# A change to a kernel

A Trainium2 kernel in raw Bass. Each change is traced through the code before it is run; then its result is given, and at the end why.

## The inputs

From the reference program:

~~~python
D_MODEL = 1024
BATCH = 1
SEQ = 256
DEPTH = 1
HG_HEADS = 4
HG_KEY_DIM = 128
HG_VAL_DIM = 128
HG_CHUNK = 64
HG_QK_W = HG_HEADS * HG_KEY_DIM
HG_V_W = HG_HEADS * HG_VAL_DIM
ATT_Q_HEADS = 8
ATT_KV_HEADS = 2
ATT_HEAD_DIM = 64
ATT_GROUP = ATT_Q_HEADS // ATT_KV_HEADS
ATT_Q_W = ATT_Q_HEADS * ATT_HEAD_DIM
ATT_KV_W = ATT_KV_HEADS * ATT_HEAD_DIM
WINDOW = 128
ATT_BLOCK = 128
ROPE_THETA = 500000.0
ROPE_DIM = ATT_HEAD_DIM // 4
N_EXPERTS = 32
TOP_K = 4
D_EXPERT = D_MODEL
SWIGLU_ALPHA = 1.702
SWIGLU_LIMIT = 7.0
MOE_BLOCK = 128
EPS = 1e-6
IN_WIDTHS = (HG_QK_W, HG_QK_W, HG_V_W, HG_V_W, ATT_Q_W, ATT_KV_W, ATT_KV_W, D_MODEL, D_MODEL)
IN_WIDTH = HG_QK_W * 2 + HG_V_W * 2 + ATT_Q_W + ATT_KV_W * 2 + D_MODEL * 2
SB_HEADS = 8
SB_HEAD_DIM = 64
SB_WIDTH = SB_HEADS * SB_HEAD_DIM
Q_BLOCK = 128
CONV_GROUPS = 8
CONV_GROUP_DIM = 64
CONV_WIDTH = CONV_GROUPS * CONV_GROUP_DIM
CONV_KSIZE = 3
N_BRANCHES = 2
N_GROUPS = 4
EXPERTS_PER_GROUP = 8
TOP_K_IN_GROUP = 2
def setup_inputs(seed=0):
    out = dict(first_inputs(seed))
    for name, value in second_inputs(seed + 1).items():
        if name != "x":
            out[name + "_2"] = value
    return out
def setup_inputs(seed=0):
    import zlib
    import numpy as np
    out = dict(_drawn_inputs(seed))
    spreads = {}
    factors = {'norm1_gain': 3.552,
     'lower_bound_logits': 4.565,
     'hg_norm_gain': 3.014,
     'q_norm_gain': 8.0,
     'k_norm_gain': 8.0,
     'attn_sinks': 30.616,
     'b_router': 17.082,
     'b_up': 31.144,
     'b_down': 37.063,
     'q_norm_g_2': 4.111,
     'k_norm_g_2': 3.646,
     'b_router_group_2': 16.838,
     'b_router_expert_2': 17.361,
     'norm2_gain': 4.813,
     'norm_ffn_g_2': 2.684}
    for name, (base, spread) in spreads.items():
        noise = np.random.default_rng([zlib.crc32(name.encode()), seed]).standard_normal(out[name].shape)
        drawn = base * np.exp(spread * noise) if base else spread * noise
        out[name] = __import__('jax').numpy.asarray(drawn.astype(out[name].dtype))
    for name, factor in factors.items():
        out[name] = (out[name] * factor).astype(out[name].dtype)
    return out
~~~

## The kernel

This version passes the check below. Parts that the changes do not touch are left out, as marked.

~~~python
import numpy as np
import concourse.bass as bass
from concourse import mybir
from contextlib import ExitStack
F32 = mybir.dt.float32
F32R = mybir.dt.float32r
I32 = mybir.dt.int32
U32 = mybir.dt.uint32
ALU = mybir.AluOpType
ACT = mybir.ActivationFunctionType
AX = mybir.AxisListType.X
P = 128
SEQ, D = 256, 1024
TT, KD = SEQ // P, D // P
EPS = 1e-6
NSLOT, SLOTW = 6, 4096
CH, SUB = 64, 16
EXP_CAP = 80.0
HH, AH, KVH, HD = 4, 8, 2, 64
NE, CAP, CAP2 = 32, 64, 32
EXTRA, EXTRA2 = SEQ // CAP - 1, SEQ // CAP2 - 1
NQ = NE // 4
# ... lines 23 to 55 left out
A1MAP = dict(h=(0, 8), acc=(8, 8), g1=(16, 4), a2=(20, 4), sh2=(24, 4), g2=(28, 4), gain=(32, 4),
             q=(0, 4), k=(4, 4), b=(8, 4), v=(12, 4), tmp=(16, 4), reset=(16, 4), qt=(20, 4), oT=(20, 4), vv=(24, 1),
             st=(24, 2), kt=(26, 10), kdT=(26, 4), o=(30, 4), qk=(36, 6), pT1=(36, 4), gates=(42, 16), s=(58, 12),
             attT=(58, 4), gs=(62, 4), rt=(66, 3), qkT=(70, 6), pT0=(70, 8), state=(70, 6))
MMAP = dict(h=(0, 8), acc=(8, 8), gain=(32, 4), xg=(42, 4), glu=(46, 2), lin=(48, 2), sg=(50, 2), act=(52, 2), aT=(54, 2),
            ye=(56, 4), swT=(60, 1), selS=(61, 1), selW=(62, 1), bup=(63, 4), braw=(67, 4), gT=(40, 1), selB=(41, 0.5),
            expert=(41.5, 0.25), g2h=(58, 2), bdown=(71, 4), rt=(75, 3))
M2MAP = dict(xg=(8, 4), ye=(12, 4), x0=(20, 16), glu=(36, 1), sg=(37, 1), act=(38, 1), aT=(39, 1), swT=(40, 1), selS=(41, 1),
             x1=(42, 16), x2=(58, 16), selW=(74, 1))
A2MAP = dict(h=(0, 8), qkT=(0, 8), v=(8, 4), attT=(12, 4), qk=(16, 8), z=(16, 12), sp=(28, 12), gates=(42, 16),
             tmp=(58, 4), cu=(62, 4.125), cb=(66.125, 4), cv=(70.125, 4), gain=(16, 4))
# ... lines 67 to 79 left out
def program(nc, t, out):
    ctx = ExitStack()
    with ctx:
# ... lines 83 to 85 left out
        def S(name):
            if name not in sems:
                sems[name] = ctx.enter_context(nc.semaphore(name))
            return sems[name]
# ... lines 90 to 96 left out
        hT, hT_r = sb_twice("hT", [P, KD, SEQ])
        modrow = sb("modrow", [P, 3, 512])
# ... lines 99 to 105 left out
        arena, arena_r = sb_twice("arena", [P, int(ARENA * KB)])
        PS = ctx.enter_context(nc.psum_tensor("PS", [P, 8, 512], F32))
# ... lines 108 to 110 left out
        def sm(name, n=None):
            a, w = SMALL[name]
            return small[:, a:a + (n or w)]
        def at(m, name, lo=0, n=None, mem=arena):
            a, w = m[name]
            a = int(a * KB) + lo
            return mem[:, a:a + (n if n else int(w * KB) - lo)]
        ident = C("ident")
# ... lines 119 to 121 left out
        gain = at(A1MAP, "gain")
# ... lines 123 to 126 left out
        A2 = at(A1MAP, "a2")
        SH2 = at(A1MAP, "sh2")
# ... lines 129 to 175 left out
        ROUNDS = big_rounds()
# ... lines 177 to 204 left out
        PIECES = []
# ... lines 206 to 287 left out
        def kt_view(i):
            lo = 8 * SUB * i * (i + 1)
            return at(A1MAP, "kt", lo, 256 * (i + 1)).rearrange("p (g j) -> p g j", g=16)
# ... lines 291 to 299 left out
        G, SL = rt_part(TT, NE + 4), rt_part(TT, NE + 4)
        M, LG = rt_part(TT, NE), rt_part(TT, 36)
# ... lines 302 to 309 left out
        xg2 = at(M2MAP, "xg")
        glu2, sg2, act2, aT2, swT2, selS2, selW2, ye2 = (at(M2MAP, n) for n in ("glu", "sg", "act", "aT", "swT", "selS", "selW", "ye"))
# ... lines 312 to 314 left out
        selS = at(MMAP, "selS")
# ... lines 316 to 321 left out
        def gate_sig(act, r, n, m):
# ... lines 323 to 329 stand in the diff
                act.wait_ge(S("x_ready"), 2 * (k - 2) + i + 1)
                if k == 3:
                    nc.scalar.activation(squares[:, 4 * i:4 * i + 4, :], x[:, i, :].rearrange("p (k n) -> p k n", k=4),
                                         ACT.Square, accum_out=sm("ss")[:, i:i + 1]).then_inc(S("squares"), 1)
                else:
                    for tile in range(TT):
                        a = 4 * i + 2 * tile
                        nc.scalar.activation(squares[:, a:a + 2, :],
# ... lines 338 to 349 stand in the diff
                                 PS[:, 0, :].rearrange("p (i q k) -> p i k q", i=2, k=2), ACT.Copy).then_inc(S(f"{X}_xgt"), 1)
            act.wait_ge(S(f"{X}_xgT_done"), g + 1)
            nc.scalar.activation(xg1, PS[:, 0, :], ACT.Copy).then_inc(S(f"{X}_xg"), 1)
        def moe1_act(act, X, it, last):
            act.wait_ge(S(f"{X}_glu"), it + 1)
            nc.scalar.activation(sg, glu, ACT.Sigmoid, scale=1.702).then_inc(S(f"{X}_sg"), 1)
# ... lines 356 to 363 stand in the diff
            if not last:
                moe2_act_gather(act, X, it + 1)
            for b in range(2):
                act.wait_ge(S(f"{X}_down_done"), 2 * it + b + 1)
                nc.scalar.activation(ye2[:, 512 * b:512 * (b + 1)], PS[:, b, :], ACT.Copy).then_inc(S(f"{X}_ye"), 1)
        def mm(o, w, m, first, last):
            return nc.tensor.matmul(o, w, m, start=first, stop=last)
        def keep_warm(n, bank):
            for _ in range(n):
# ... lines 373 to 389 stand in the diff
            mm(PS[:, 5, 64:96], C("ones"), M[:, 0, :], True, False)
            mm(PS[:, 5, 64:96], C("before"), M[:, 1, :], False, True)
            mm(PS[:, 5, 128:160], C("ones"), M[:, 0, :], True, False)
            mm(PS[:, 5, 128:160], C("ones"), M[:, 1, :], False, True).then_inc(S("positions"), 1)
        def moe1_gather(pe, X, g, sel):
            pe.wait_ge(S(f"{X}_sel"), sel)
# ... lines 396 to 399 left out
            last.then_inc(S(f"{X}_gath_done"), 1)
# ... lines 401 to 405 left out
        def moe1_bias(pe, X, sel):
            pe.wait_ge(S(f"{X}_sel"), sel)
            for b in range(2):
                mm(PS[:, 2 + b, :], selB, bup[:, 512 * b:512 * (b + 1)], True, False)
        def moe1_scatter(pe, X, it, by_tile=False):
# ... lines 411 to 420 left out
        def moe1_pe(pe, X, it, sel, arrived, first, last, meanwhile=None):
            pe.wait_ge(S(f"{X}_xg"), it + 1)
            for i in range(4):
                arrived(pe, i)
                w = moe1_dst(i)
                for kk in range(2):
                    c = 128 * (2 * (i % 2) + kk) + 64 * (i // 2)
                    for b in range(2):
                        for half in range(2):
                            n = half * 1024 + b * 512
                            mm_ = mm(PS[64 * half:64 * half + 64, 2 + b, :], xg1[:, c:c + CAP],
                                     w[:, kk, n:n + 512], False, i == 3 and kk == 1)
                mm_.then_inc(S(f"{X}_up_done"), 1)
            if not last:
                moe1_gather(pe, X, it + 1, sel + 2)
            if not first:
                moe1_scatter(pe, X, it - 1)
            elif meanwhile:
                meanwhile()
            pe.wait_ge(S(f"{X}_act"), it + 1)
            for i in range(4):
                mm_ = nc.tensor.transpose(PS[:, 1, i * P:(i + 1) * P], actb[:, i * P:(i + 1) * P], ident)
            mm_.then_inc(S(f"{X}_at_done"), 1)
            for i in range(TT):
                mm_ = nc.tensor.transpose(PS[:, 2, i * P:(i + 1) * P], selW[:, i * P:(i + 1) * P], ident)
            mm_.then_inc(S(f"{X}_swt_done"), 1)
            if not last:
                moe1_gather_T(pe, X, it + 1)
            pe.wait_ge(S(f"{X}_aT"), it + 1)
            for i in range(2):
                arrived(pe, 4 + i)
                w = moe1_dst(4 + i)
                for kk in range(4):
                    for dh in range(2):
                        c = kk * P + i * CAP
                        mm_ = mm(PS[64 * dh:64 * dh + 64, 1, :], aT[:, c:c + CAP], w[:, kk, dh * 512:(dh + 1) * 512],
                                 i == 0 and kk == 0, i == 1 and kk == 3)
                mm_.then_inc(S(f"{X}_down_done"), 1)
            if last:
                pe.wait_ge(S(f"{X}_swt"), it + 1)
                moe1_scatter(pe, X, it, True)
# ... lines 462 to 477 stand in the diff
            for i in range(2):
                if last and i == 1:
                    pe.wait_ge(S(f"{X}_added"), 2 * it + 2)
                    keep_warm(6, 7)
# ... lines 482 to 487 stand in the diff
                                               moe2_dst(where, 2 * i + j // 2)[:, 8 * (j % 2) + k, :],
                                               start=k == 0, stop=k == KD - 1, tile_position=(0, CAP2 * j))
# ... lines 490 to 503 stand in the diff
            arrived(pe, 5)
# ... lines 505 to 518 left out
        V = nc.vector
        def bc_mid(a, n):
            return a.rearrange("p (o w) -> p o w", o=1).broadcast_to([a.shape[0], n, a.shape[1]])
# ... lines 522 to 530 stand in the diff
            V.tensor_scalar(selB[:, 64:128], C("ones")[:, 0:64], expert[:, col], C("from_here")[:, 64:65], ALU.mult, ALU.mult)
            for i in range(TT):
                last = V.tensor_scalar(selW[:, i * P:(i + 1) * P].rearrange("p (a w) -> p a w", a=2), bc_mid(iota, 2),
# ... lines 534 to 540 stand in the diff
        def moe1_add(v, X, it, scat):
# ... lines 542 to 544 left out
        def moe1_dve(v, X, it, e, p, iota, first, last, meanwhile=None):
# ... lines 546 to 572 left out
            if last:
                v.wait_ge(S(f"{X}_added"), it + 1)
                for i in range(TT):
                    v.wait_ge(S(f"{X}_scat_tile"), TT * p + i + 1)
# ... lines 577 to 596 stand in the diff
            v.wait_ge(S(f"{X}_gu_done"), 2 * it + 2)
# ... lines 598 to 606 left out
        def _(sp):
# ... lines 608 to 745 left out
        def _(act):
# ... lines 747 to 835 left out
            A(bup, braw, ACT.Copy).then_inc(S("b_up_upper"), 1)
            for n in range(22, 25):
                split_upper(act, n)
            for n in range(2):
                act.wait_ge(S("merged"), n + 1)
# ... lines 841 to 848 stand in the diff
# ... lines 849 to 896 left out
            for g in range(2):
                act.wait_ge(S("sb_d"), g + 1)
                c = slice(1536 * g, 1536 * (g + 1))
                A(z[:, c], z[:, c], ACT.Exp).then_inc(S("sb_a"), 1)
# ... lines 901 to 904 left out
            for n in range(2):
                act.wait_ge(S("merged"), n + 3)
                A(hT_up[:, 4 * n:4 * n + 4, :], at(A2MAP, "gates", 1024 * n, 1024).rearrange("p (k t) -> p k t", k=4),
                  ACT.Copy).then_inc(S("merged_upper"), 1)
                if n == 0:
# ... lines 910 to 917 stand in the diff
# ... lines 918 to 933 left out
        def _(pe):
            aux = [0]
            def aux_bank():
                r = aux[0]
                aux[0] += 1
                if r >= 2:
                    pe.wait_ge(S("aux_free"), r - 1)
                return PS[:, 4 + r % 2, :]
# ... lines 942 to 1032 left out
            for r in range(3):
# ... lines 1034 to 1037 left out
                last.then_inc(S("aux_done"), 1)
# ... lines 1039 to 1042 left out
            pe.wait_ge(S("att_qkT"), 3)
# ... lines 1044 to 1059 stand in the diff
            ada(10)
            s = at(A1MAP, "s").rearrange("p (h n) -> p h n", h=AH)
            pe.wait_ge(S("att_p"), 1)
            for b in range(3):
                for r in range(2):
# ... lines 1065 to 1067 left out
                    last.then_inc(S("aux_done"), 1)
# ... lines 1069 to 1073 left out
            for r in range(2):
# ... lines 1075 to 1080 left out
                last.then_inc(S("aux_done"), 1)
# ... lines 1082 to 1093 stand in the diff
            kd = at(A1MAP, "b").rearrange("p (h t) -> p h t", h=HH)
            kdT = at(A1MAP, "kdT").rearrange("p (t h k) -> p t h k", t=TT, h=HH)
            vals = at(A1MAP, "v").rearrange("p (t h v) -> p t h v", t=TT, h=HH)
            for i in range(TT):
# ... lines 1098 to 1100 left out
                last.then_inc(S("aux_done"), 1)
            for c in range(3):
# ... lines 1103 to 1107 left out
                last.then_inc(S("aux_done"), 1)
            split_cols(8)
            st = at(A1MAP, "st").rearrange("p (h t i) -> p h t i", h=HH, t=TT)
            qb = at(A1MAP, "q").rearrange("p (h t) -> p h t", h=HH)
            states = at(A1MAP, "state").rearrange("p (c h v) -> p c h v", c=3, h=HH)
# ... lines 1113 to 1127 stand in the diff
                mm(aux_bank(), spread_row(j), modrow[:, b, :], True, True).then_inc(S("aux_done"), 1)
# ... lines 1129 to 1134 stand in the diff
                o = aux_bank()
# ... lines 1136 to 1138 left out
                last.then_inc(S("aux_done"), 1)
# ... lines 1140 to 1147 left out
            for j in range(2):
# ... lines 1149 to 1158 stand in the diff
            for i in range(TT):
                last = nc.tensor.transpose(PS[0:NE, 6, i * P:(i + 1) * P], G[:, i, 0:NE], ident)
# ... lines 1161 to 1167 stand in the diff
                pe.wait_ge(S("bdown_scaled"), 1)
# ... lines 1169 to 1172 left out
                last.then_inc(S("bias_rows"), 1)
            def arrival(e):
                def arrived(pe, i):
# ... lines 1176 to 1187 stand in the diff
                        def arrived(pe, i):
# ... lines 1189 to 1206 stand in the diff
                split_tokens(r + n)
# ... lines 1208 to 1210 left out
            qkT2 = at(A2MAP, "qkT").rearrange("p (b t) -> p b t", b=8)
            pe.wait_ge(S("sb_qk"), 1)
            for n in range(4):
                o = aux_bank()
                for j in range(2):
                    for i in range(TT):
                        last = nc.tensor.transpose(o[:, (2 * j + i) * P:(2 * j + i + 1) * P], qk2[:, i, 2 * n + j, :], ident)
# ... lines 1218 to 1228 stand in the diff
            for hh in range(8):
# ... lines 1230 to 1234 left out
                mm(o[:, 256:384], C("from_here"), spv[:, hh, 256:384], True, True).then_inc(S("aux_done"), 1)
# ... lines 1236 to 1240 left out
            for n in range(2):
# ... lines 1242 to 1248 left out
                last.then_inc(S("aux_done"), 1)
            split_cols(r + 11, cv_up, cv_low)
            pe.wait_ge(S("sb_oT"), 2)
            for n in range(2):
# ... lines 1253 to 1265 stand in the diff
                def arrived(pe, i):
# ... lines 1267 to 1276 stand in the diff
                        def arrived(pe, i):
# ... lines 1278 to 1287 stand in the diff
            def sig(ins, name):
                count[name] = count.get(name, 0) + 1
                ins.then_inc(S(name), 1)
                v.wait_ge(S(name), count[name])
            def L(ins):
                sig(ins, "v_step")
            def aux_bank():
                r = aux[0]
                aux[0] += 1
                v.wait_ge(S("aux_done"), r + 1)
                return PS[:, 4 + r % 2, :]
# ... lines 1299 to 1301 left out
            TS, TV, STT, CP = V.tensor_scalar, V.tensor_tensor, V.scalar_tensor_tensor, V.tensor_copy
# ... lines 1303 to 1362 left out
            v.wait_ge(S("hT_A"), 1)
# ... lines 1364 to 1372 stand in the diff
            vv = at(A1MAP, "vv").rearrange("p (t d) -> p t d", t=TT)
# ... lines 1374 to 1559 left out
            for j in range(2):
# ... lines 1561 to 1566 stand in the diff
                sig(TV(oT_low[:, 2 * r:2 * r + 2, :], o, oT_up[:, 2 * r:2 * r + 2, :], ALU.subtract), "hg_oT")
# ... lines 1568 to 1611 left out
            for j in range(2):
                c = slice(512 * j, 512 * (j + 1))
# ... lines 1614 to 1620 stand in the diff
                if name != "n3":
                    L(TV(ss[:, 0:2], ss[:, 0:2], ss[:, 2:4], ALU.add))
                sig(TS(ss[:, 0:2], ss[:, 0:2], 1.0 / D, EPS, ALU.mult, ALU.add), "mean_square")
# ... lines 1624 to 1636 stand in the diff
            for i in range(TT):
# ... lines 1638 to 1666 left out
            def largest_count(f, m):
                L(V.reduce_max(CMAX[:, 0:1], PS[:, 5, 128:160], axis=AX))
# ... lines 1669 to 1675 stand in the diff
            sig(CP(GT, PS[0:NE, 6, 0:256]), "gT_copy")
            more = v.value_load(flag[0:1, 0:1], min_val=0, max_val=SEQ)
            def bias_rows():
                v.wait_ge(S("bias_rows"), 1)
                sig(TV(xflat, xflat, PS[:, 4:8, :].rearrange(flat), ALU.add), "m1_added")
            v.wait_ge(S("m1_gath_done"), 1)
            moe1_select_tokens(1, iota0).then_inc(S("m1_sel"), 1)
# ... lines 1683 to 1686 left out
            with v.If(more > CAP):
                with v.Fori(0, EXTRA) as p:
                    iop = C("iota")[:, bass.ds(CAP * p + CAP, CAP)]
                    base = NE * (p + 1)
# ... lines 1691 to 1695 left out
# ... lines 1696 to 1716 stand in the diff
# ... lines 1717 to 1820 left out
            for j in range(2):
                c = slice(512 * j, 512 * (j + 1))
# ... lines 1823 to 1834 stand in the diff
# ... lines 1835 to 1869 left out
# ... lines 1870 to 1876 stand in the diff
# ... lines 1877 to 1880 left out
# ... lines 1881 to 1888 stand in the diff
# ... lines 1889 to 1906 left out
~~~

## The check

Each version is built for the chip and then run in the instruction-level simulator with its race detector on. The run must end, and the outputs must be finite and agree with the reference within bounds. A version can fail by a data race, a semaphore race, a deadlock, NaN or inf, wrong values, a read of memory that it has not written, or a refusal by the build. The simulator fills memory that was never written with NaN and refuses most reads of bytes that still belong to an earlier tile.

## Change 1, to the kernel above

~~~diff
--- before.py
+++ after.py
@@ -323,7 +323,7 @@
             act.wait_ge(S("big_done"), r + 1)
             nc.scalar.activation(at(m, "gates", 1024 * n, 1024), PS[:, banks(r), :], ACT.Sigmoid)\
                 .then_inc(S("big_free_A"), 1)
-        def rms_sums(act, n, squares):
+        def rms_sums(act, n, squares, between=None):
             k = int(n[1])
             nc.scalar.sqrt(sm("nm")[:, 0:1], C("ones")[:, 0:1])
             for i in range(2):
@@ -338,12 +338,10 @@
                                              x[:, tile, 512 * i:512 * (i + 1)].rearrange("p (k n) -> p k n", k=2),
                                              ACT.Square, accum_out=sm("ss")[:, 2 * i + tile:2 * i + tile + 1])\
                             .then_inc(S("squares"), 1)
+                if i == 0 and between:
+                    between()
             act.wait_ge(S("mean_square"), k)
             nc.scalar.sqrt(sm("rs"), sm("ss")[:, 0:2]).then_inc(S("rms"), 1)
-        def hT_copy_act(act, n):
-            act.wait_ge(S("h_transposed"), 2 * int(n[1]))
-            nc.scalar.activation(hT[:, :, P:256], PS[:, 2:4, :].rearrange("p b (k n) -> p (b k) n", n=P), ACT.Copy)\
-                .then_inc(S("hT_A"), 1)
         def moe1_act_gather(act, X, g):
             act.wait_ge(S(f"{X}_gath_done"), g + 1)
             nc.scalar.activation(xgt.rearrange("p (i k q) -> p i k q", i=2, k=2),
@@ -356,8 +354,9 @@
             if not last:
                 moe1_act_gather(act, X, it + 1)
         def moe2_act_gather(act, X, g):
-            act.wait_ge(S(f"{X}_gath_done"), g + 1)
-            nc.scalar.activation(xg2, PS[:, 0:2, :], ACT.Copy).then_inc(S(f"{X}_xg"), 1)
+            for b in range(2):
+                act.wait_ge(S(f"{X}_gath_done"), 2 * g + b + 1)
+                nc.scalar.activation(xg2[:, 512 * b:512 * (b + 1)], PS[:, b, :], ACT.Copy).then_inc(S(f"{X}_xg"), 1)
         def moe2_act(act, X, it, last):
             act.wait_ge(S(f"{X}_gu_done"), 2 * it + 1)
             nc.scalar.activation(sg2, PS[:, 2, 0:256], ACT.Sigmoid).then_inc(S(f"{X}_sg"), 1)
@@ -373,17 +372,22 @@
                 mm(PS[:, bank, :], ident, consts[:, 0:512], True, True)
         def transpose_h(pe, n):
             for i in range(TT):
-                pe.wait_ge(S("h"), 2 * (int(n[1]) - 1) + i + 1)
+                pe.wait_ge(S("h"), 7 if n == "n4" else 2 * (int(n[1]) - 1) + i + 1)
                 for k in range(KD):
                     c = (k % 4) * P
                     last = nc.tensor.transpose(PS[:, 2 * i + k // 4 if n != "n1" else 2 * (k // 4) + i, c:c + P], h[:, i, k * P:(k + 1) * P], ident)
                 last.then_inc(S("h_transposed"), 1)
-        def router_mm(pe, n, w, ne):
-            for i in range(TT):
-                pe.wait_ge(S("hT_A" if i else "hT_V"), int(n[1]))
-                for k in range(KD):
-                    last = mm(PS[:, 4, 64 * i:64 * i + ne], hT[:, k, i * P:(i + 1) * P], w[:, k, :], k == 0, k == KD - 1)
-            last.then_inc(S("logits"), 1)
+        def transpose_half(pe, half):
+            pe.wait_ge(S("h"), 3 + half)
+            for i in range(TT):
+                for k in range(4):
+                    c = (4 * half + k) * P
+                    last = nc.tensor.transpose(PS[:, 2 * half + i, k * P:(k + 1) * P], h[:, i, c:c + P], ident)
+            last.then_inc(S("h_transposed"), 1)
+        def router_mm(w, ne, i, ks):
+            for k in ks:
+                last = mm(PS[:, 4 + i, 0:ne], hT[:, k, i * P:(i + 1) * P], w[:, k, :], k == 0, k == KD - 1)
+            return last
         def positions_mm(pe, n):
             pe.wait_ge(S("mask"), int(n[1]) // 2)
             mm(PS[:, 5, 0:32], C("before"), M[:, 0, :], True, True)
@@ -462,16 +466,17 @@
             else:
                 pe.wait_ge(S(f"{X}_swt"), it + 1)
                 moe1_bias(pe, X, sel + 3)
-        def moe2_gather(pe, X, g, sel):
-            pe.wait_ge(S(f"{X}_sel"), sel)
+        def moe2_gather(pe, X, g):
+            pe.wait_ge(S(f"{X}_sel"), 2 * g + 1)
             for k in range(KD):
                 for i in range(TT):
                     last = mm(PS[:, k // 4, (k % 4) * P:(k % 4 + 1) * P], h[:, i, k * P:(k + 1) * P],
                               selS2[:, i * P:(i + 1) * P], i == 0, i == TT - 1)
-            last.then_inc(S(f"{X}_gath_done"), 1)
-        def moe2_pe(pe, X, it, sel, where, arrived, last):
-            pe.wait_ge(S(f"{X}_sel"), sel + 1)
-            pe.wait_ge(S(f"{X}_xg"), it + 1)
+                if k % 4 == 3:
+                    last.then_inc(S(f"{X}_gath_done"), 1)
+        def moe2_pe(pe, X, it, where, arrived, last):
+            pe.wait_ge(S(f"{X}_sel"), 2 * it + 2)
+            pe.wait_ge(S(f"{X}_xg"), 2 * it + 1)
             for i in range(TT):
                 mm_ = nc.tensor.transpose(PS[:, 0, i * P:(i + 1) * P], selW2[:, i * P:(i + 1) * P], ident)
             mm_.then_inc(S(f"{X}_swt_done"), 1)
@@ -482,6 +487,8 @@
                 arrived(pe, 2 * i)
                 arrived(pe, 2 * i + 1)
                 for k in range(KD):
+                    if i == 0 and k == 4:
+                        pe.wait_ge(S(f"{X}_xg"), 2 * it + 2)
                     for j in range(4):
                         q = slice(CAP2 * j, CAP2 * (j + 1))
                         mm_ = nc.tensor.matmul(PS[q, 2 + i, 0:256], xg2[:, k * P + CAP2 * j:k * P + CAP2 * (j + 1)],
@@ -490,14 +497,14 @@
                 mm_.then_inc(S(f"{X}_gu_done"), 1)
             pe.wait_ge(S(f"{X}_swt"), it + 1)
             if not last:
-                moe2_gather(pe, X, it + 1, sel + 2)
+                moe2_gather(pe, X, it + 1)
             pe.wait_ge(S(f"{X}_act"), it + 1)
             for i in range(2):
                 mm_ = nc.tensor.transpose(PS[:, 2, i * P:(i + 1) * P], act2[:, i * P:(i + 1) * P], ident)
             mm_.then_inc(S(f"{X}_at_done"), 1)
             pe.wait_ge(S(f"{X}_aT"), it + 1)
             if not last:
-                pe.wait_ge(S(f"{X}_xg"), it + 2)
+                pe.wait_ge(S(f"{X}_xg"), 2 * it + 4)
             if last:
                 keep_warm(2, 7)
             arrived(pe, 4)
@@ -522,9 +529,8 @@
         def bc_last(a, n):
             return a.rearrange("p (g o) -> p g o", o=1).broadcast_to([a.shape[0], a.shape[1], n])
         def moe1_select_tokens(e, iota):
-            for i in range(TT):
-                last = V.tensor_scalar(selS[:, i * CAP:(i + 1) * CAP], iota, SL[:, i, bass.ds(e, 1)], None, ALU.is_equal)
-            return last
+            return V.tensor_tensor(selS.rearrange("p (i s) -> p i s", i=TT)[:, :, 0:CAP], bc_mid(iota, TT),
+                                   SL[:, :, bass.ds(e, 1)].broadcast_to([P, TT, CAP]), ALU.is_equal)
         def moe1_select_rows(e, iota):
             col = bass.ds(e, 1)
             V.tensor_scalar(selB[:, 0:64], C("ones")[:, 0:64], expert[:, col], C("before")[:, 64:65], ALU.mult, ALU.mult)
@@ -534,7 +540,7 @@
                                        SL[:, i, col], G[:, i, col], ALU.is_equal, ALU.mult)
             return last
         def moe1_select_first(v, X, g, iota):
-            moe1_select_tokens(0, iota)
+            moe1_select_tokens(0, iota).then_inc(S(f"{X}_sel"), 1)
             moe1_select_rows(0, iota).then_inc(S(f"{X}_sel"), 1)
             v.wait_ge(S(f"{X}_gath_done"), g + 1)
             moe1_select_tokens(1, iota).then_inc(S(f"{X}_sel"), 1)
@@ -577,20 +583,23 @@
                     add = V.tensor_tensor(x[:, i, :], x[:, i, :], PS[:, 4 + 2 * i:6 + 2 * i, :].rearrange("p b n -> p (b n)"),
                                           ALU.add)
                 add.then_inc(S(f"{X}_added"), 1)
-        def moe2_select(X, e0, iota):
-            for i in range(TT):
-                for j in range(4):
-                    c = i * P + j * CAP2
-                    col = bass.ds(e0 + j, 1)
-                    V.tensor_scalar(selS2[:, c:c + CAP2], iota, SL[:, i, col], None, ALU.is_equal)
-                    last = V.tensor_scalar(selW2[:, c:c + CAP2], iota, SL[:, i, col], G[:, i, col], ALU.is_equal, ALU.mult)
+        def moe2_select(v, X, g, e0, iota):
+            cols_ = bass.ds(e0, 4)
+            for i in range(TT):
+                tile = selS2[:, i * P:(i + 1) * P].rearrange("p (j s) -> p j s", j=4)
+                last = V.tensor_tensor(tile, bc_mid(iota, 4), bc_last(SL[:, i, cols_], CAP2), ALU.is_equal)
+            last.then_inc(S(f"{X}_sel"), 1)
+            v.wait_ge(S(f"{X}_sel"), 2 * g + 1)
+            for i in range(TT):
+                s_, w_ = (a[:, i * P:(i + 1) * P].rearrange("p (j s) -> p j s", j=4) for a in (selS2, selW2))
+                last = V.tensor_tensor(w_, s_, bc_last(G[:, i, cols_], CAP2), ALU.mult)
             last.then_inc(S(f"{X}_sel"), 1)
         def moe2_dve(v, X, it, quad, iota, last):
             v.wait_ge(S(f"{X}_swt_done"), it + 1)
             V.tensor_copy(swT2, PS[:, 0, 0:256]).then_inc(S(f"{X}_swt"), 1)
             if not last:
-                v.wait_ge(S(f"{X}_gath_done"), it + 1)
-                moe2_select(X, 4 * quad + 4, iota)
+                v.wait_ge(S(f"{X}_gath_done"), 2 * it + 2)
+                moe2_select(v, X, it + 1, 4 * quad + 4, iota)
             v.wait_ge(S(f"{X}_sg"), it + 1)
             V.tensor_tensor(glu2, PS[:, 2, 0:256], sg2, ALU.mult).then_inc(S(f"{X}_glu"), 1)
             v.wait_ge(S(f"{X}_glu"), it + 1)
@@ -841,8 +850,15 @@
                 A(hT_up[:, 4 * n:4 * n + 4, :], at(A1MAP, "gates", 1024 * n, 1024).rearrange("p (k t) -> p k t", k=4),
                   ACT.Copy).then_inc(S("merged_upper"), 1)
                 split_upper(act, 25 + n)
-            rms_sums(act, "n2", at(A1MAP, "gates", 0, 2048).rearrange("p (k t) -> p k t", k=KD))
-            hT_copy_act(act, "n2")
+            def first_half():
+                act.wait_ge(S("h_transposed"), 3)
+                A(hT[:, 0:4, :].rearrange("p k (i n) -> p i k n", i=TT), PS[:, 0:2, :].rearrange("p i (k n) -> p i k n", n=P),
+                  ACT.Copy).then_inc(S("hT_A"), 1)
+            rms_sums(act, "n2", at(A1MAP, "gates", 0, 2048).rearrange("p (k t) -> p k t", k=KD), first_half)
+            act.wait_ge(S("h_transposed"), 4)
+            for i in range(TT):
+                A(hT[:, 4:8, i * P:(i + 1) * P], PS[:, 2 + i, :].rearrange("p (k n) -> p k n", n=P), ACT.Copy)\
+                    .then_inc(S("hT_A"), 1)
             for i in range(TT):
                 act.wait_ge(S("r1_arg"), i + 1)
                 A(EX[:, i, 0:4], EX[:, i, 0:4], ACT.Exp, accum_out=ESUM[:, i:i + 1])\
@@ -910,8 +926,9 @@
                     split_upper(act, M0 + 25)
             split_upper(act, M0 + 26)
             split_upper(act, M0 + 27)
-            rms_sums(act, "n4", at(A2MAP, "h").rearrange("p (k t) -> p k t", k=KD))
-            hT_copy_act(act, "n4")
+            rms_sums(act, "n4", at(MMAP, "acc").rearrange("p (k t) -> p k t", k=KD))
+            act.wait_ge(S("h_transposed"), 7)
+            A(hT[:, :, 0:P], PS[:, 0:2, :].rearrange("p b (k n) -> p (b k) n", n=P), ACT.Copy).then_inc(S("hT_A"), 1)
             act.wait_ge(S("r2_arg"), TT)
             for i in range(TT):
                 A(GEX[:, i, 0:4], GEX[:, i, 0:4], ACT.Exp, accum_out=GSUM[:, i:i + 1])\
@@ -1044,16 +1061,19 @@
             def att_score(o, hh, qtile, keys):
                 q = slice(64 * (hh % 2), 64 * (hh % 2) + 64)
                 return mm(o, qkT[q, hh // 2, qtile * P:(qtile + 1) * P], qkT[q, 4 + hh // 4, 0:keys], True, True)
-            for r in range(2):
-                o = aux_bank()
-                for j in range(4):
-                    last = att_score(o[:, j * P:(j + 1) * P], 2 * j + r, 0, P)
-                last.then_inc(S("aux_done"), 1)
-            for r in range(4):
-                o = aux_bank()
+            o = [aux_bank() for _ in range(2)]
+            for j in range(4):
+                for r in range(2):
+                    last = att_score(o[r][:, j * P:(j + 1) * P], 2 * j + r, 0, P)
+                    if j == 3:
+                        last.then_inc(S("aux_done"), 1)
+            for g in range(2):
+                o = [aux_bank() for _ in range(2)]
                 for j in range(2):
-                    last = att_score(o[:, j * 256:(j + 1) * 256], 4 * (r // 2) + r % 2 + 2 * j, 1, 256)
-                last.then_inc(S("aux_done"), 1)
+                    for r in range(2):
+                        last = att_score(o[r][:, j * 256:(j + 1) * 256], 4 * g + r + 2 * j, 1, 256)
+                        if j == 1:
+                            last.then_inc(S("aux_done"), 1)
             split_tokens(5)
             ada(9)
             split_cols(6)
@@ -1082,12 +1102,13 @@
             pe.wait_ge(S("hg_scores_in"), 1)
             o = aux_bank().rearrange("p (g i) -> p g i", g=8)
             qt = at(A1MAP, "qt").rearrange("p (g i) -> p g i", g=16)
-            for hc in range(16):
-                q0 = 64 * (hc % 2)
+            for g in range(8):
                 for i in range(4):
                     n = SUB * (i + 1)
-                    last = mm(o[q0:q0 + n, hc // 2, SUB * i:SUB * i + SUB], kt_view(i)[:, hc, :],
-                              qt[:, hc, SUB * i:SUB * i + SUB], True, True)
+                    for par in range(2):
+                        hc, q0 = 2 * g + par, 64 * par
+                        last = mm(o[q0:q0 + n, g, SUB * i:SUB * i + SUB], kt_view(i)[:, hc, :],
+                                  qt[:, hc, SUB * i:SUB * i + SUB], True, True)
             last.then_inc(S("aux_done"), 1)
             split_cols(7)
             pe.wait_ge(S("hg_kd"), 1)
@@ -1113,15 +1134,15 @@
             pe.wait_ge(S("hg_st"), 1)
             for i in range(TT):
                 o = aux_bank()
-                for par in range(2):
-                    c, q = 2 * i + par, slice(64 * par, 64 * par + 64)
-                    if c:
-                        pe.wait_ge(S("hg_state"), c)
-                    for hh in range(HH):
-                        oo = o[q, hh * P:(hh + 1) * P]
-                        last = mm(oo, st[q, hh, i, :], vals[q, i, hh, :], True, c == 0)
+                pe.wait_ge(S("hg_state"), 2 * i + 1)
+                halves = [(2 * i + par, slice(64 * par, 64 * par + 64)) for par in range(2)]
+                for hh in range(HH):
+                    for c, q in halves:
+                        last = mm(o[q, hh * P:(hh + 1) * P], st[q, hh, i, :], vals[q, i, hh, :], True, c == 0)
+                    for c, q in halves:
                         if c:
-                            last = mm(oo, qb[:, hh, c * CH:(c + 1) * CH], states[:, c - 1, hh, :], False, True)
+                            last = mm(o[q, hh * P:(hh + 1) * P], qb[:, hh, c * CH:(c + 1) * CH], states[:, c - 1, hh, :],
+                                      False, True)
                 last.then_inc(S("aux_done"), 1)
             split_cols(9)
             def spread(b, j):
@@ -1129,6 +1150,10 @@
             pe.wait_ge(S("modrow"), 3)
             for j in range(4):
                 spread(1, j)
+            o = aux_bank()
+            for c in range(4):
+                last = nc.tensor.transpose(o[:, c * P:(c + 1) * P], modrow[:, 1, c * P:(c + 1) * P], ident)
+            last.then_inc(S("aux_done"), 1)
             pe.wait_ge(S("hg_out"), 1)
             ho = at(A1MAP, "o").rearrange("p (t h v) -> p t h v", t=TT, h=HH)
             for r in range(2):
@@ -1149,10 +1174,22 @@
                 spread(2, j)
             split_tokens(14, ready="merged_lower")
             split_tokens(15)
-            keep_warm(7, 7)
-            transpose_h(pe, "n2")
-            router_mm(pe, "n2", sm("w_r1").rearrange("p (k n) -> p k n", k=KD), NE)
-            keep_warm(4, 7)
+            w_r1 = sm("w_r1").rearrange("p (k n) -> p k n", k=KD)
+            transpose_half(pe, 0)
+            pe.wait_ge(S("gain_free"), 1)
+            for k in range(KD):
+                last = mm(PS[:, 6, 480:512], sm("shiftT")[:, k:k + 1].broadcast_to([P, P]), w_r1[:, k, :], k == 0, k == KD - 1)
+            last.then_inc(S("logits"), 1)
+            keep_warm(1, 7)
+            transpose_half(pe, 1)
+            pe.wait_ge(S("hT_A"), 2)
+            for i in range(TT):
+                router_mm(w_r1, NE, i, range(4))
+            for i in range(TT):
+                pe.wait_ge(S("hT_A"), 3 + i)
+                last = router_mm(w_r1, NE, i, range(4, KD))
+            last.then_inc(S("logits"), 1)
+            keep_warm(2, 7)
             positions_mm(pe, "n2")
             keep_warm(1, 7)
             pe.wait_ge(S("weights"), 1)
@@ -1161,7 +1198,7 @@
             last.then_inc(S("gT"), 1)
             moe1_gather(pe, "m1", 0, 1)
             pe.wait_ge(S("b_up_split"), 1)
-            moe1_bias(pe, "m1", 1)
+            moe1_bias(pe, "m1", 2)
             moe1_gather_T(pe, "m1", 0)
             def bias_rows():
                 pe.wait_ge(S("gT_copy"), 1)
@@ -1176,12 +1213,12 @@
                     sl, n = loaded(MOE1 + i)
                     pe.wait_ge(sl, 16 * e + n)
                 return arrived
-            moe1_pe(pe, "m1", 0, 0, arrival(0), True, False, bias_rows)
+            moe1_pe(pe, "m1", 0, 1, arrival(0), True, False, bias_rows)
             pe.wait_ge(S("m1_flag"), 1)
             more = pe.value_load(flag[0:1, 0:1], min_val=0, max_val=SEQ)
             with pe.Fori(1, NE - 1) as e:
-                moe1_pe(pe, "m1", e, e, arrival(e), False, False)
-            moe1_pe(pe, "m1", NE - 1, NE - 1, arrival(NE - 1), False, True)
+                moe1_pe(pe, "m1", e, e + 1, arrival(e), False, False)
+            moe1_pe(pe, "m1", NE - 1, NE, arrival(NE - 1), False, True)
             with pe.If(more > CAP):
                 with pe.Fori(0, EXTRA) as p:
                     def again(e):
@@ -1189,18 +1226,18 @@
                             if i == 0:
                                 pe.wait_ge(S("x1_loaded"), 96 * (NE * p + e) + 96)
                         return arrived
-                    base, sel = NE * (p + 1), (NE + 1) * (p + 1)
+                    base, sel = NE * (p + 1), (NE + 2) * (p + 1)
                     moe1_gather(pe, "m1", base, sel + 1)
-                    moe1_bias(pe, "m1", sel + 1)
+                    moe1_bias(pe, "m1", sel + 2)
                     moe1_gather_T(pe, "m1", base)
-                    moe1_pe(pe, "m1", base, sel, again(0), True, False)
+                    moe1_pe(pe, "m1", base, sel + 1, again(0), True, False)
                     with pe.Fori(1, NE - 1) as e:
-                        moe1_pe(pe, "m1", base + e, sel + e, again(e), False, False)
-                    moe1_pe(pe, "m1", base + NE - 1, sel + NE - 1, again(NE - 1), False, True)
+                        moe1_pe(pe, "m1", base + e, sel + e + 1, again(e), False, False)
+                    moe1_pe(pe, "m1", base + NE - 1, sel + NE, again(NE - 1), False, True)
             keep_warm(6, 2)
             transpose_h(pe, "n3")
-            pe.wait_ge(S("hT_V"), 3)
-            pe.wait_ge(S("hT_A"), 3)
+            pe.wait_ge(S("hT_V"), 2)
+            pe.wait_ge(S("hT_A"), 5)
             pe.wait_ge(S("hT_lower"), 2)
             r = R2
             for n in range(3):
@@ -1218,11 +1255,14 @@
                 last.then_inc(S("aux_done"), 1)
             split_cols(r + 5)
             pe.wait_ge(S("sb_qkT"), 4)
-            for hh in range(8):
-                q, m = slice(64 * (hh % 2), 64 * (hh % 2) + 64), hh // 2
-                o = aux_bank()
-                mm(o[:, 0:256], qkT2[q, 4 + m, 0:P], qkT2[q, m, :], True, True)
-                mm(o[:, 256:384], qkT2[q, 4 + m, P:256], qkT2[q, m, P:256], True, True).then_inc(S("aux_done"), 1)
+            for m in range(4):
+                o = [aux_bank() for _ in range(2)]
+                for par in range(2):
+                    q = slice(64 * par, 64 * par + 64)
+                    mm(o[par][:, 0:256], qkT2[q, 4 + m, 0:P], qkT2[q, m, :], True, True)
+                for par in range(2):
+                    q = slice(64 * par, 64 * par + 64)
+                    mm(o[par][:, 256:384], qkT2[q, 4 + m, P:256], qkT2[q, m, P:256], True, True).then_inc(S("aux_done"), 1)
             for n in range(6, 9):
                 split_cols(r + n)
             spv = at(A2MAP, "sp").rearrange("p (h n) -> p h n", h=8)
@@ -1253,13 +1293,16 @@
                 split_cols(r + 12 + n, sb_up, hT_low[:, 0:4, :])
             for n in range(2):
                 split_tokens(r + 14 + n, cv_low, "merged_lower" if n == 0 else None)
-            keep_warm(6, 7)
+            keep_warm(3, 7)
             transpose_h(pe, "n4")
-            router_mm(pe, "n4", sm("w_r2").rearrange("p (k n) -> p k n", k=KD), 36)
-            keep_warm(5, 7)
+            for i in range(TT):
+                pe.wait_ge(*((S("hT_V"), 3) if i else (S("hT_A"), 6)))
+                last = router_mm(sm("w_r2").rearrange("p (k n) -> p k n", k=KD), 36, i, range(KD))
+            last.then_inc(S("logits"), 1)
+            keep_warm(2, 7)
             positions_mm(pe, "n4")
-            keep_warm(4, 7)
-            moe2_gather(pe, "m2", 0, 1)
+            keep_warm(1, 7)
+            moe2_gather(pe, "m2", 0)
             pe.wait_ge(S("m2_flag"), 1)
             more = pe.value_load(flag[0:1, 1:2], min_val=0, max_val=SEQ)
             def arrival2(q, register=None):
@@ -1267,10 +1310,10 @@
                     wait(pe, quad_loaded(q, i, register))
                 return arrived
             for q in range(2):
-                moe2_pe(pe, "m2", q, q, q, arrival2(q), False)
+                moe2_pe(pe, "m2", q, q, arrival2(q), False)
             with pe.Fori(2, NQ - 1) as q:
-                moe2_pe(pe, "m2", q, q, 2, arrival2(2, q), False)
-            moe2_pe(pe, "m2", NQ - 1, NQ - 1, 2, arrival2(NQ - 1), True)
+                moe2_pe(pe, "m2", q, 2, arrival2(2, q), False)
+            moe2_pe(pe, "m2", NQ - 1, 2, arrival2(NQ - 1), True)
             with pe.If(more > CAP2):
                 with pe.Fori(0, EXTRA2) as p:
                     def again2(q):
@@ -1278,10 +1321,10 @@
                             if i == 0:
                                 pe.wait_ge(S("x2_loaded"), 96 * (NQ * p + q) + 96)
                         return arrived
-                    moe2_gather(pe, "m2", NQ * (p + 1), NQ * (p + 1) + 1)
+                    moe2_gather(pe, "m2", NQ * (p + 1))
                     with pe.Fori(0, NQ - 1) as q:
-                        moe2_pe(pe, "m2", NQ * (p + 1) + q, NQ * (p + 1) + q, 2, again2(q), False)
-                    moe2_pe(pe, "m2", NQ * (p + 1) + NQ - 1, NQ * (p + 1) + NQ - 1, 2, again2(NQ - 1), True)
+                        moe2_pe(pe, "m2", NQ * (p + 1) + q, 2, again2(q), False)
+                    moe2_pe(pe, "m2", NQ * (p + 1) + NQ - 1, 2, again2(NQ - 1), True)
         @block.vector
         def _(v):
             count, aux = {}, [0]
@@ -1364,9 +1407,6 @@
             sig(TV(hT_low, h_full, hT_up, ALU.subtract), "hT_lower")
             for n in range(1, 4):
                 split_lower(v, n)
-            def hT_copy_dve(name):
-                v.wait_ge(S("h_transposed"), 2 * int(name[1]) - 1)
-                sig(CP(hT[:, :, 0:P], PS[:, 0:2, :].rearrange("p b (k n) -> p (b k) n", n=P)), "hT_V")
             flat = "p b n -> p (b n)"
             q, k, b, tmp = (at(A1MAP, n) for n in ("q", "k", "b", "tmp"))
             qk = at(A1MAP, "qk").rearrange("p (t g d) -> p t g d", t=TT, d=HD)
@@ -1561,6 +1601,8 @@
                 sig(CP(G1[:, 512 * j:512 * (j + 1)], aux_bank()), "aux_free")
             for j in range(2):
                 sig(CP(SH2[:, 512 * j:512 * (j + 1)], aux_bank()), "aux_free")
+            sig(CP(sm("shiftT").rearrange("p (j c) -> p j c", j=2),
+                   aux_bank().rearrange("p (c n) -> p n c", c=4)[:, 64:128:32, :]), "aux_free")
             for r in range(2):
                 o = aux_bank().rearrange("p (m t) -> p m t", m=2)
                 L(CP(oT_up[:, 2 * r:2 * r + 2, :], o))
@@ -1614,7 +1656,7 @@
                 o = begin(14 + j)
                 sig(TV(xt.rearrange("p (t n) -> p t n", t=TT), o, bc_mid(G1[:, c], TT), ALU.mult), "big_free_V")
                 sig(TV(x[:, :, c], x[:, :, c], xt.rearrange("p (t n) -> p t n", t=TT), ALU.add), "x_ready")
-                L(TV(h[:, :, c], x[:, :, c], bc_mid(A2[:, c], TT), ALU.mult))
+                sig(TV(h[:, :, c], x[:, :, c], bc_mid(A2[:, c], TT), ALU.mult), "h")
             def rms(name, squares):
                 v.wait_ge(S("squares"), squares)
                 ss = sm("ss")
@@ -1624,13 +1666,19 @@
                 v.wait_ge(S("rms"), int(name[1]))
                 L(V.reciprocal(sm("rs"), sm("rs")))
             rms("n2", 6)
-            for i in range(TT):
-                sig(STT(out=h[:, i, :], in0=h[:, i, :], scalar=sm("rs")[:, i:i + 1], in1=SH2, op0=ALU.mult, op1=ALU.add),
-                    "h")
-            hT_copy_dve("n2")
             v.wait_ge(S("logits"), 1)
-            logits = PS[:, 4, 0:64 * TT].rearrange("p (t e) -> p t e", t=TT)
-            L(TV(LG[:, :, 0:NE], logits[:, :, 0:NE], bc_mid(sm("b_r1"), TT), ALU.add))
+            TV(sm("b_r1"), sm("b_r1"), PS[:, 6, 480:512], ALU.add)
+            v.wait_ge(S("h_transposed"), 4)
+            for i in range(TT):
+                last = STT(out=h[:, i, :], in0=h[:, i, :], scalar=sm("rs")[:, i:i + 1], in1=SH2, op0=ALU.mult, op1=ALU.add)
+            L(last)
+            def logits(n, name, ne):
+                v.wait_ge(S("logits"), n)
+                for i in range(TT):
+                    last = STT(out=LG[:, i, 0:ne], in0=PS[:, 4 + i, 0:ne], scalar=sm("rs")[:, i:i + 1], in1=sm(name),
+                               op0=ALU.mult, op1=ALU.add)
+                L(last)
+            logits(2, "b_r1", NE)
             for i in range(TT):
                 L(V.max(V8[:, i, :], LG[:, i, 0:NE]))
                 sig(TS(EX[:, i, :], V8[:, i, :], V8[:, i, 0:1], None, ALU.subtract), "r1_arg")
@@ -1669,7 +1717,7 @@
                 sig(CP(flag[:, f:f + 1], CMAX[:, 0:1]), f"{m}_flag")
             slot_numbers(1)
             iota0 = C("iota")[:, 0:CAP]
-            moe1_select_tokens(0, iota0)
+            moe1_select_tokens(0, iota0).then_inc(S("m1_sel"), 1)
             moe1_select_rows(0, iota0).then_inc(S("m1_sel"), 1)
             largest_count(0, "m1")
             v.wait_ge(S("gT"), 1)
@@ -1696,21 +1744,17 @@
             for i in range(TT):
                 sig(V.memset(sm("ang"), 0.0), "x_ready")
             split_lower(v, M0 + 0)
-            def gained(name, g):
+            def gained(g):
                 for i in range(TT):
-                    out_, x_, g_ = h[:, i, :], x[:, i, :], g
-                    if name == "n4":
-                        out_ = out_.rearrange("p (k q) -> p q k", k=KD)
-                        x_, g_ = (a.rearrange("p (q k) -> p q k", k=KD) for a in (x_, g_))
-                    sig(STT(out=out_, in0=x_, scalar=sm("rs")[:, i:i + 1], in1=g_, op0=ALU.mult, op1=ALU.mult), "h")
+                    sig(STT(out=h[:, i, :], in0=x[:, i, :], scalar=sm("rs")[:, i:i + 1], in1=g, op0=ALU.mult, op1=ALU.mult), "h")
             rms("n3", 8)
             v.wait_ge(S("gain"), 32)
-            gained("n3", gain)
+            gained(gain)
             v.wait_ge(S("h_transposed"), 5)
             o = PS[:, 0:2, :].rearrange("p b (k n) -> p (b k) n", n=P)
             sig(CP(hT_up[:, :, 0:P], o), "hT_V")
             TV(hT_low[:, :, 0:P], o, hT_up[:, :, 0:P], ALU.subtract)
-            v.wait_ge(S("hT_A"), 3)
+            v.wait_ge(S("hT_A"), 5)
             sig(TV(hT_low[:, :, P:256], PS[:, 2:4, :].rearrange("p b (k n) -> p (b k) n", n=P), hT_up[:, :, P:256],
                    ALU.subtract), "hT_lower")
             for n in range(1, 4):
@@ -1823,12 +1867,20 @@
                 o = begin(R2 + 14 + j)
                 sig(TV(x[:, :, c], x[:, :, c], o, ALU.add), "big_free_V")
                 sig(V.memset(sm("ang"), 0.0), "x_ready")
+                v.wait_ge(S("ffn_gain"), 16)
+                for i in range(TT):
+                    last = TV(h[:, i, :].rearrange("p (k q) -> p q k", k=KD)[:, 64 * j:64 * (j + 1), :],
+                              x[:, i, c].rearrange("p (q k) -> p q k", k=KD),
+                              at(A2MAP, "gain")[:, c].rearrange("p (q k) -> p q k", k=KD), ALU.mult)
+                if j:
+                    sig(last, "h")
             rms("n4", 12)
-            v.wait_ge(S("ffn_gain"), 16)
-            gained("n4", at(A2MAP, "gain"))
-            hT_copy_dve("n4")
-            v.wait_ge(S("logits"), 2)
-            L(TV(LG[:, :, :], logits[:, :, 0:36], bc_mid(sm("b_r2"), TT), ALU.add))
+            v.wait_ge(S("h_transposed"), 8)
+            sig(CP(hT[:, :, P:256], PS[:, 2:4, :].rearrange("p b (k n) -> p (b k) n", n=P)), "hT_V")
+            for i in range(TT):
+                last = TS(h[:, i, :], h[:, i, :], sm("rs")[:, i:i + 1], None, ALU.mult)
+            L(last)
+            logits(3, "b_r2", 36)
             L(CP(GL[:, :, 0:4], LG[:, :, 0:4]))
             for i in range(TT):
                 last = V.max(GV8[:, i, :], GL[:, i, :])
@@ -1870,7 +1922,7 @@
             L(to_all(G, W8))
             slot_numbers(2)
             iota2 = C("iota")[:, 0:CAP2]
-            moe2_select("m2", 0, iota2)
+            moe2_select(v, "m2", 0, 0, iota2)
             largest_count(1, "m2")
             more = v.value_load(flag[0:1, 1:2], min_val=0, max_val=SEQ)
             for _ in range(2):
@@ -1881,8 +1933,8 @@
             with v.If(more > CAP2):
                 with v.Fori(0, EXTRA2) as p:
                     iop = C("iota")[:, bass.ds(CAP2 * p + CAP2, CAP2)]
-                    v.wait_ge(S("m2_gath_done"), NQ * (p + 1))
-                    moe2_select("m2", 0, iop)
+                    v.wait_ge(S("m2_gath_done"), 2 * NQ * (p + 1))
+                    moe2_select(v, "m2", NQ * (p + 1), 0, iop)
                     with v.Fori(0, NQ - 1) as q:
                         moe2_dve(v, "m2", NQ * (p + 1) + q, q, iop, False)
                     moe2_dve(v, "m2", NQ * (p + 1) + NQ - 1, NQ - 1, iop, True)
~~~

### Trace

1. Hunks in order.
 - `rms_sums` gains `between`; `hT_copy_act` goes.
 - `moe2_act_gather` copies bank by bank (banks 0, 1; `_xg` +2 per trip).
 - `transpose_half` is new (banks 0-3); `router_mm` uses banks 4 and 5, split by k; the n4 wait is `h` 7.
 - `moe2_gather`/`moe2_pe`: `_sel`, `_gath_done` and `_xg` count two per trip.
 - `moe1_select_tokens` becomes one `tensor_tensor` on `selS`; `moe1_select_first` signals `_sel` once more; `moe2_select` is rewritten.
 - ACT n2/n4: `hT_A` counts 2, 3, 4 and 6; the n4 squares move to MMAP `acc`.
 - PE: attention scores, hg scores, hg output and sb scores are interleaved; one aux round transposes `modrow`; `shiftT` times `w_r1` goes to bank 6; `m1_sel` numbers shift by one.
 - DVE: `shiftT` copy, `b_r1` fold, late scaling of `h`, `logits` count 1, 2, 3, n4 gain product per half.

2. Counters `h`, `h_transposed`, `hT_A`, `hT_V`. n1 leaves `h`=2. n2 gives 3 and 4 by halves, n3 gives 5 and 6, n4 signals once at j=1: 7. `transpose_h` waits 5, 6 for n3 and 7 for n4. `h_transposed` goes 2, 4, 6, 8; the waits 3, 4, 5, 7, 8 match. `hT_V` is 1 after n1, 2 at n3, 3 at n4; `hT_A` is 1, then 2, 3, 4, then 5 and 6. The PE waits 2, `3 + i`, 5 and 6 agree.

3. Does `between` form a cycle? ACT waits `h_transposed` 3 after its j=0 squares. PE needs `h` 3, which DVE signals in its j=0 trip without ACT's j=1 squares. There is no cycle. The ACT copy reads banks 0-1 while PE writes 2-3, so no bank is shared.

4. Banks 4 and 5 for the logits. PE waits `hT_A` 2, which follows `h` 3, and that follows the last aux read in DVE order. Each bank holds one open group: k 0-3 and then 4-7, with start only at k=0. The Trainium skill's PSUM page says a start clears written bits over the bank and the written quadrants; the other tile is in the other bank, so its partial sum stands.

5. `shiftT`. Chunk 4b+j sits at partition 32j, so b=1, j=2,3 is shift2 at partitions 64 and 96. After the transpose, `"p (c n) -> p n c"` with `64:128:32` gives [P,2,4], column 4j+c, feature 128(4j+c)+p: the k order of `w_r1`. The PE order (four spreads, transpose, two `ho` rounds) matches DVE's reads. The full `modrow[:, 1, :]` was already the spread's moving operand. The `SMALL` entry and the `gain_free` increment are on lines left out; no fault can be based on them. Algebra: rs·(x·A2)·w + shift·w + b is the old logit.

6. In-place scaling of `h` for n2 waits `h_transposed` 4, after both transposes have read it; the gather comes behind `m1_sel`, later in DVE order. For n4 the same scaling waits 8.

7. Interleaved scores. Each pair takes two aux banks, parity 0 into one and parity 1 into the other, and increments in round order. Head 4g+r+2j equals the old formula. The hg output opens a group on partitions 0-63 and another on 64-127: different quadrants, and head hh closes before hh+1 starts. The wait 2i+1 gives 1 and 3, covering c=1 and c=2,3. These close.

8. `m1_sel` counts. Tokens(0)=1, rows(0)=2, tokens(1)=3. Gather 0 waits 1, bias waits 2, and trip 0 with sel=1 waits sel+2=3 for gather 1. Each middle trip carries the same +1; the extra pass uses base (NE+2)(p+1). They agree.

9. The bytes that `moe1_select_tokens` writes. Old: `selS[:, i * CAP:(i + 1) * CAP]`, tile 0 at columns 0-63, tile 1 at 64-127. New: `selS.rearrange("p (i s) -> p i s", i=TT)[:, :, 0:CAP]`. How wide is `selS`? `selS = at(MMAP, "selS")` with `selS=(61, 1)` is one KB per partition. KB is 256 elements: `kt` has 10 KB for 256·(1+2+3+4)=2560 elements, and `selW`, also width 1, is indexed to 2·128. So s=128: tile 0 goes to 0-63 and tile 1 to 128-191. Columns 64-127 are no longer written.

10. Does the reader move too? The body of `moe1_gather` (lines 396-399) is left out and so untouched. With the earlier version passing, it can only have used columns 0-127, where tile 1's selection was. It now takes 64-127 for tokens 128-255. This holds for every expert and extra pass.

11. What do those bytes hold? They are arena 61.25-61.5 KB, inside A1MAP `s` (58-70) and then `attT` (58-62), both written in the attention phase. The arena is one raw tensor, so the bytes count as written, and the values are old finite attention data. The old writers are many waits behind, so no race follows. Each gathered row gets a dense mix of tokens 128-255 instead of a selection from them. The SwiGLU result is wrong wherever a slot is used, and `selW` scatters it back with real gate weights. The error is finite and large.

12. moe2. `_sel` is 2g+1 after selS2 and 2g+2 after selW2. DVE waits `_gath_done` 2it+2 before rewriting selS2 and `_swt_done` before selW2. PE waits `_xg` 2it+1 before its bank 0 transposes, 2it+2 at k=4, and 2it+4 before the down product. `selS2` keeps i·P, its old layout. The extra pass waits 2·NQ·(p+1). All agree.

13. n4 squares in `acc` (8-16 KB) overlie `v` and `attT`; PE's last reads of those precede the merged rounds that release `x_ready`. That closes.

14. Weighing: the semaphores and banks traced close. The certain fault is the `selS` stride, 128 against 64, met on every schedule in the first expert. The run should end, stay finite and give wrong outputs. The main doubt is over left-out names such as `shiftT`.

Verdict before the run: it gives wrong values (chance of passing: 6 in 100).

### Result

The version read memory that it had not written, or went out of bounds.

~~~text
RuntimeError: Attempt to read data for sbuf tensor arena (id: 21) accessed memory that's potentially conflicting with
  - arena_r (line 84, 
~~~

## Trying a fix

Step 9 found the stride. Its unwritten columns 64-127 of `selS` are bytes of `arena` that the gather reads; the message, cut after `line 84`, names the alias `arena_r`, likely their last writer. Step 11's wrong-values ending gives way to a refused read.

~~~diff
--- before.py
+++ after.py
@@ -530,5 +530,5 @@
             return a.rearrange("p (g o) -> p g o", o=1).broadcast_to([a.shape[0], a.shape[1], n])
         def moe1_select_tokens(e, iota):
-            return V.tensor_tensor(selS.rearrange("p (i s) -> p i s", i=TT)[:, :, 0:CAP], bc_mid(iota, TT),
+            return V.tensor_tensor(selS[:, 0:TT * CAP].rearrange("p (i s) -> p i s", i=TT), bc_mid(iota, TT),
                                    SL[:, :, bass.ds(e, 1)].broadcast_to([P, TT, CAP]), ALU.is_equal)
         def moe1_select_rows(e, iota):
~~~

Slicing `selS` to `TT * CAP` = 128 columns before the rearrange makes s = 64, so tile 1 lands in columns 64-127, where the earlier version wrote it. The single comparison and every semaphore count stay. `selS2` and `selW2` already slice by tile, so the slip does not recur there. The remaining risk is a later fault behind the refused read, chiefly in the second router or the expert loops, whose left-out lines cannot be checked. Chance of passing: 83 in 100.

The patched version passed the check.

The pass bears out the stride as the fault, and that no second fault hid behind it in this check. It does not show which instruction wrote columns 64-127 before, nor that the gather was the reader: its body is left out, and the try inferred it. The patch cures the layout and keeps the single comparison, giving up nothing; the patched version was not run on a chip.

## Why change 1 failed

The deciding rule is the check's own: most reads are refused where their bytes still belong to an earlier tile, even when finite data lies there. Before the change, the write `selS[:, i * CAP:(i + 1) * CAP]` renewed every column that the gather took, as step 10 infers, under the name `arena` in which the message reports the read.

A chip would be harmed too: if the left-out gather reads columns 64-127, as step 10 infers, it would multiply tokens 128-255 by stale contents instead of a selection (not run).

The trace in hindsight. Steps 9 and 10 found the stride and the moved columns. Step 11 went wrong: "The arena is one raw tensor, so the bytes count as written". The printed line `arena, arena_r = sb_twice("arena", ...)` gives the storage two names, and `def at(m, name, lo=0, n=None, mem=arena)` ties each view to one of them. The step did not ask under which name the old bytes had been written, though the stated check refuses most reads of bytes that still belong to an earlier tile.

Step 14 named the stride rightly, but carried the error on by predicting that the run would end with finite wrong values; the checker stopped at the read.

To carry over. When a rewritten write splits a buffer by `rearrange`, compute the stride from the view's full width and compare it with the columns the unchanged reader takes. For a column left unwritten in storage with two names, ask which name last wrote it before forecasting mere wrong values.
